# A change to a kernel

A Trainium2 kernel in raw Bass. Each change is traced through the code before it is run; then its result is given, and at the end why.

## The inputs

From the reference program:

~~~python
D_MODEL = 1024
BATCH = 1
SEQ = 1024
DEPTH = 1
N_MIXERS = 4
RMS_EPS = 1e-6
Q_BLOCK = 128
SSD_D_INNER = 2 * D_MODEL
SSD_HEAD_DIM = 64
SSD_HEADS = SSD_D_INNER // SSD_HEAD_DIM
SSD_GROUPS = 8
SSD_HEADS_PER_GROUP = SSD_HEADS // SSD_GROUPS
SSD_STATE = 128
SSD_CONV = 4
SSD_CHUNK = 128
SSD_CONV_DIM = SSD_D_INNER + 2 * SSD_GROUPS * SSD_STATE
SSD_IN_DIM = SSD_D_INNER + SSD_CONV_DIM + SSD_HEADS
SB_HEAD_DIM = 64
SB_HEADS = D_MODEL // SB_HEAD_DIM
LRU_WIDTH = 1408
LRU_BLOCKS = 16
LRU_BLOCK_DIM = LRU_WIDTH // LRU_BLOCKS
LRU_CONV = 4
LRU_C = 8.0
DIFF_HEAD_DIM = 64
DIFF_HEADS = D_MODEL // (2 * DIFF_HEAD_DIM)
ROPE_THETA = 10000.0
MOE_GROUPS = 4
MOE_EXPERTS_PER_GROUP = 8
MOE_EXPERTS = MOE_GROUPS * MOE_EXPERTS_PER_GROUP
MOE_TOP_K = 2
MOE_FF = 512
MOE_ROW_BLOCK = 128
kernel_name = 'hybrid_ssd_stickbreak_rglru_diffattn_hmoe'
~~~

The reference program's inputs, by name, type and shape:

~~~text
x: float32 [1, 1024, 1024]
positions: int32 [1, 1024]
norm_mix: float32 [1, 1024]
norm_ffn: float32 [1, 1024]
ssd_w_in: float32 [1, 1024, 6176]
ssd_conv_w: float32 [1, 4, 4096]
ssd_conv_b: float32 [1, 4096]
ssd_dt_bias: float32 [1, 32]
ssd_a_log: float32 [1, 32]
ssd_d: float32 [1, 32]
ssd_norm: float32 [1, 2048]
ssd_w_out: float32 [1, 2048, 1024]
sb_w_in: float32 [0, 1024, 3072]
sb_w_out: float32 [0, 1024, 1024]
lru_w_in: float32 [0, 1024, 2816]
lru_conv_w: float32 [0, 4, 1408]
lru_conv_b: float32 [0, 1408]
lru_w_rg: float32 [0, 16, 88, 88]
lru_b_rg: float32 [0, 16, 88]
lru_w_ig: float32 [0, 16, 88, 88]
lru_b_ig: float32 [0, 16, 88]
lru_lambda: float32 [0, 1408]
lru_w_out: float32 [0, 1408, 1024]
diff_w_in: float32 [0, 1024, 3072]
diff_q_norm: float32 [0, 64]
diff_k_norm: float32 [0, 64]
diff_lam_q1: float32 [0, 64]
diff_lam_k1: float32 [0, 64]
diff_lam_q2: float32 [0, 64]
diff_lam_k2: float32 [0, 64]
diff_sub_norm: float32 [0, 128]
diff_w_out: float32 [0, 1024, 1024]
moe_w_group: float32 [1, 1024, 4]
moe_b_group: float32 [1, 4]
moe_w_expert: float32 [1, 1024, 32]
moe_b_expert: float32 [1, 32]
moe_w_gate: float32 [1, 32, 1024, 512]
moe_w_up: float32 [1, 32, 1024, 512]
moe_w_down: float32 [1, 32, 512, 1024]
~~~

## The kernel

This version passes the check below. Parts that the changes do not touch are left out, as marked.

~~~python
from contextlib import ExitStack
import concourse.bass as bass
from concourse import mybir
ALU = mybir.AluOpType
ACT = mybir.ActivationFunctionType
AX = mybir.AxisListType
F32 = mybir.dt.float32
F32R = mybir.dt.float32r
I32 = mybir.dt.int32
U32 = mybir.dt.uint32
BF16 = mybir.dt.bfloat16
P = 128
# ... lines 13 to 91 left out
def mamba(nc, hacc, rt, weights, xg, spare, x, norm_w, w_in, conv_w, conv_b, dt_bias, a_log, d_skip, y_norm, w_out, acum_dram,
# ... lines 93 to 95 left out
    NT = T // P
# ... lines 97 to 102 left out
    with ExitStack() as ctx:
# ... lines 104 to 123 left out
        S = sb("S", [P, 2, GCH])
# ... lines 125 to 211 left out
        tcb_done = sem("tcb_done")
        btok_done = sem("btok_done")
        xdt_steps = sem("xdt_steps")
        cbm_done = sem("cbm_done")
# ... lines 216 to 258 left out
        def nxt(G, n=1):
# ... lines 260 to 262 left out
        def wait(eng, s, G, per, add):
            if G[0] is None and G[1] * per + add <= 0:
                return
            eng.wait_ge(s, val(G, per, add))
        def states(n):
            return n if n < NT else n - 1
# ... lines 269 to 477 left out
                    nc.gpsimd.tensor_tensor(rsx[:, k:k + 1], msx[:, k:k + 1], mhalf[:, k:k + 1], ALU.pow).then_inc(rs2_done, 1)
            def route_consts():
                g = nc.gpsimd
                exact = dict(allow_small_or_imprecise_dtypes=True)
                wait(pool, conv_steps, (None, LASTG), 32, 32)
                wait(pool, proj_done, (None, LASTG), NU, NU)
                g.memset(wraw[:, :, EG:8], 0.0).then_inc(table_consts, 1)
                g.memset(biasb[:, EG:8], -3e38).then_inc(table_consts, 1)
                g.iota(rt.iota_e[:], pattern=[[1, NE]], base=0, channel_multiplier=0, **exact).then_inc(table_consts, 1)
                g.iota(rt.place_no[:], pattern=[[1, P]], base=1, channel_multiplier=0, **exact).then_inc(table_consts, 1)
                g.iota(rt.token[:], pattern=[[P, NT]], base=-int(PADROW), channel_multiplier=1, **exact
                       ).then_inc(table_consts, 1)
                g.iota(group_of, pattern=[[1, EG], [0, EPG]], base=0, channel_multiplier=0, **exact).then_inc(table_consts, 1)
                g.memset(ones16, 1.0).then_inc(table_consts, 1)
                g.tensor_copy(tri16, tri[:]).then_inc(table_consts, 1)
                g.memset(xg[:], 0.0).then_inc(table_consts, 1)
            def router_weights():
                pool.wait_ge(router_loaded, 16 * 8)
                pool.wait_ge(table_consts, 9)
                nc.gpsimd.tensor_tensor(wr, wraw, nw2[:].unsqueeze(2).to_broadcast([P, KD, LGW]), ALU.mult).then_inc(wr_done, 1)
            groups(pool, body)
            root_h(NT - 1)
        @block.scalar
        def _(act):
            def tile_high(t, half):
                slot = half
                nc.scalar.activation(wh[:, t % 2, half * 4:half * 4 + 4, :],
                                     raw[:, slot, :].rearrange("p (k n) -> p k n", k=4), ACT.Copy).then_inc(w_hi, 1)
            def free_slot(G, t):
                wait(act, proj_done, G, NU, (-1, 0, 2, 4, 6, 8)[t])
            act.wait_ge(const_steps, 4)
            nc.scalar.activation(junk[:, 0:NT], mhalf[:], ACT.Square).then_inc(table_ready, 1)
            act.wait_ge(const_steps, 8)
            act.wait_ge(table_ready, 1)
            def square_x(i):
                act.wait_ge(x_loaded[i], 16)
                if i >= 1:
                    act.wait_ge(sumsq_done, i)
                nc.scalar.activation(junk, hacc[:, i, :], ACT.Square, accum_out=ssq[:, i:i + 1]).then_inc(sumsq_done, 1)
            square_x(0)
            square_x(1)
            for i in range(NT):
                if i + 2 < NT:
                    square_x(i + 2)
                for j in range(2):
                    act.wait_ge(xT_done, 2 * i + j + 1)
                    nc.scalar.activation(uTh[:, 4 * j:4 * j + 4, i * P:(i + 1) * P],
                                         tcb_ps[j][:], ACT.Copy).then_inc(uhi_done, 1)
                if i in (1, 2):
                    act.wait_ge(raw_loaded[i - 1], 16)
                    tile_high(0, i - 1)
                if i == 3:
                    act.wait_ge(wdt_loaded, 16)
                    nc.scalar.activation(wh[:, 1], wdt.rearrange("p (k n) -> p k n", k=KD), ACT.Copy).then_inc(wd_hi, 1)
            def copy_unit(G, i):
                t, half = UNITS[i]
                wait(act, conv_steps, G, 32, 4 * (i - 1))
                if half == 1:
                    wait(act, raw_copied, G, 8, i)
                    nc.scalar.activation(xr[:, 1, 0:3], xr[:, 0, HALF:HALF + 3], ACT.Copy).then_inc(halo_copied, 1)
                else:
                    wait(act, halo_copied, G, 4, t)
                wait(act, proj_done, G, NU, i + 1)
                nc.scalar.activation(xr[:, half, 3:3 + HALF], proj_ps[i % 2][:], ACT.Copy).then_inc(raw_copied, 1)
            def tanh_unit(G, i, par):
                t, half = UNITS[i]
                cols = slice(half * HALF, half * HALF + HALF)
                if t < 4:
                    wait(act, conv_steps, G, 32, 4 * (i + 1))
                    nc.scalar.activation(xbc[:, par, t, cols], v[:], ACT.Tanh).then_inc(tanh_done, 1)
                else:
                    wait(act, proj_done, G, NU, i + 1)
                    if half == 0:
                        wait(act, gate_steps, G, 24, -12)
                    nc.scalar.activation(zs[:, t - 4, cols], proj_ps[i % 2][:], ACT.Tanh, scale=0.5
                                         ).then_inc(tanh_done, 1)
            def exp_e(G, c):
                wait(act, sub_steps, G, 32, 4 * c + 4)
                e = E[:, c % 2].rearrange("p r l -> p (r l)")
                nc.scalar.activation(e, e, ACT.Exp).then_inc(exp_done, 1)
            def copy_b(G, c):
                if c == NT - 1:
                    return
                wait(act, tcb_done, G, NT, c + 1)
                wait(act, st_mm, G, NT - 1, states(c - 1))
                nc.scalar.activation(btok[:, c % 2, :], tcb_ps[c % 2][:, 2, :], ACT.Copy).then_inc(btok_done, 1)
            def gated(G, k):
                wait(act, gate_steps, G, 24, 3 * k + 3)
                nc.scalar.activation(sq[:], ygf[:], ACT.Square).then_inc(sq_done, 1)
                for t in range(2):
                    nc.scalar.activation(y_high(G, k)[:, t, :], ygf[:, t, :], ACT.Copy, scale=nw[:, bass.ds(val(G, 2, t), 1)]
                                         ).then_inc(yhi_done, 1)
            def piece(G, what, place):
                n = FIRST_PIECES + place
                wait(act, raw_loaded[place % 2], G, 16 * CYCLE // 2, 16 * (n // 2 + 1))
                if what == "wo":
                    j = place - (0 if is_last(G) else 2)
                    nc.scalar.activation(woh[:, j // 2, (j % 2) * 512:(j % 2) * 512 + 512], raw[:, place % 2, :],
                                         ACT.Copy).then_inc(w_hi, 1)
                else:
                    H = nxt(G, 2) if place >= CYCLE else nxt(G)
                    free_slot(H, what)
                    tile_high(what, place % 2)
            def step_sizes():
                act.wait_ge(dt_steps, 3)
                nc.scalar.activation(tmp[2], tmp[2], ACT.Exp, scale=-1.0).then_inc(dt_act, 1)
                act.wait_ge(consts_loaded, 16 * 6)
                nc.scalar.activation(alogb[:], alogb[:], ACT.Exp).then_inc(dt_act, 1)
                act.wait_ge(dt_steps, 4)
                nc.scalar.activation(tmp[4], tmp[3], ACT.Ln).then_inc(dt_act, 1)
            def decays():
                flat = "p g c r -> p (g c r)"
                act.wait_ge(cum_mm, 2)
                nc.scalar.activation(acum[:].rearrange(flat), y_ps[:, 0, :], ACT.Copy).then_inc(cum_act, 1)
                nc.scalar.activation(eac[:].rearrange(flat), y_ps[:, 0, :], ACT.Exp).then_inc(cum_act, 1)
                nc.scalar.activation(dch[:].rearrange(flat), y_ps[:, 1, :], ACT.Exp).then_inc(cum_act, 1)
            def row_sums():
                flat = "p g c r -> p (g c r)"
                for j in range(2):
                    act.wait_ge(acT_mm, 2)
                    nc.scalar.activation(acs[:, j, :], st_ps[:, 0, j * P:(j + 1) * P], ACT.Copy).then_inc(acT_sb, 1)
                act.wait_ge(dt_steps, 15)
                nc.scalar.activation(dst[:].rearrange(flat), tmp[1], ACT.Exp).then_inc(cum_act, 1)
            G0 = (None, 0)
            for i in range(10):
                t, half = UNITS[i]
                if i == 8:
                    act.wait_ge(cum_act, 4)
                if t < 4:
                    copy_unit(G0, i)
                if i == 0:
                    for j in range(2):
                        act.wait_ge(dt_mm, j + 1)
                        nc.scalar.activation(dtc[:, j * HALF:(j + 1) * HALF], out_ps[j][:], ACT.Copy).then_inc(dtc_done, 1)
                    for p in range(2):
                        act.wait_ge(raw_loaded[p], 32)
                        tile_high(1, p)
                if i == 1:
                    step_sizes()
                if i == 2:
                    decays()
                if i == 3:
                    row_sums()
                tanh_unit(G0, i, 0)
                if half == 0 and t < 4:
                    act.wait_ge(proj_done, 2 * t + 2)
                    for q in (0, 1):
                        act.wait_ge(raw_loaded[q], 16 * (t + 3))
                        tile_high(t + 2, q)
                if i == 6:
                    exp_e(G0, 0)
            copy_b(G0, 0)
            exp_e(G0, 1)
            copy_b(G0, 1)
            tanh_unit(G0, 10, 0)
            for place in (0, 1):
                act.wait_ge(raw_loaded[place], 16 * (FIRST_PIECES // 2 + 1))
                act.wait_ge(proj_done, 11)
                tile_high(0, place)
            def body(G):
                plan, early, late = steps(G)
                last = is_last(G)
                prev_b = None
                for c in range(1, 9):
                    k = c - 1
                    if prev_b is not None and prev_b[1] < 8:
                        copy_unit(*prev_b)
# ... lines 645 to 717 left out
        def _(dve):
# ... lines 719 to 758 left out
                    vec.tensor_tensor(uTl[:, 4 * j:4 * j + 4, cols], tcb_ps[j][:],
                                      uTh[:, 4 * j:4 * j + 4, cols].bitcast(F32), ALU.subtract).then_inc(ulo_done, 1)
            channel_consts()
            count = [0]
            def link(ins):
                count[0] += 1
                ins.then_inc(dt_steps, 1)
                dve.wait_ge(dt_steps, count[0])
            def gcr(ap):
                return ap.rearrange("p (g c r) -> p g c r", g=GROUPS, c=NT)
            def step_sizes():
                dve.wait_ge(dtT_mm, 2)
                b4 = dtb[:].rearrange("p (g r) -> p g r", g=GROUPS)
                for c in range(NT):
                    ins = vec.tensor_tensor(gcr(tmp[0])[:, :, c], tcb_ps[c // 4][:, c % 4, P - NH:P].rearrange("p (g r) -> p g r", g=GROUPS),
                                            b4, ALU.add)
                    if c < NT - 1:
                        ins.then_inc(halved, 1)
                count[0] += 1
                ins.then_inc(dt_steps, 1)
                dve.wait_ge(dt_steps, 1)
                dve.wait_ge(halved, 5 + NT - 1)
                link(vec.tensor_scalar(tmp[1], tmp[0], 0.0, None, ALU.max))
                link(vec.scalar_tensor_tensor(tmp[2], tmp[0], -1.0, tmp[0], ALU.mult, ALU.max))
                dve.wait_ge(dt_act, 1)
                link(vec.tensor_scalar(tmp[3], tmp[2], 1.0, None, ALU.add))
                link(vec.tensor_scalar(tmp[5], tmp[3], -1.0, None, ALU.add))
                link(vec.tensor_scalar(tmp[6], tmp[5], 0.0, None, ALU.is_equal))
                link(vec.tensor_tensor(tmp[5], tmp[5], tmp[6], ALU.add))
                link(vec.reciprocal(tmp[5], tmp[5]))
                dve.wait_ge(dt_act, 3)
                link(vec.tensor_tensor(tmp[4], tmp[4], tmp[6], ALU.add))
                link(vec.tensor_tensor(tmp[4], tmp[4], tmp[5], ALU.mult))
                link(vec.tensor_tensor(tmp[4], tmp[4], tmp[2], ALU.mult))
                dflat = dtT[:].rearrange("p g c r -> p (g c r)")
                link(vec.tensor_tensor(dflat, tmp[4], tmp[1], ALU.add))
                link(vec.tensor_scalar(alogb[:], alogb[:], -1.0, None, ALU.mult))
                a4 = alogb[:].rearrange("p (g r) -> p g r", g=GROUPS)
                for g in range(GROUPS):
                    ins = vec.tensor_tensor(gcr(tmp[7])[:, g], dtT[:, g], a4[:, g:g + 1, :].to_broadcast([P, NT, R]), ALU.mult)
                    if g < GROUPS - 1:
                        ins.then_inc(halved, 1)
                dve.wait_ge(halved, 5 + NT - 1 + GROUPS - 1)
                link(ins)
            def decay_to_end():
                dve.wait_ge(cum_act, 3)
                link(vec.tensor_tensor(tmp[1], y_ps[:, 1, :], acum[:].rearrange("p g c r -> p (g c r)"), ALU.subtract))
            def conv_unit(G, i):
                t, half = UNITS[i]
                wait(dve, raw_copied, G, 8, i + 1)
                prev = i - 1 if i else -5
                wait(dve, unit_final, G, NU, prev + 1)
                n = 4 * i
                tile = (G, 2, t) if t < 2 else (G, 1, 2 * GROUPS + (t - 2) * GROUPS)
                def w(k):
                    return cw[:, k, bass.ds(val(*tile), 1)]
                vec.tensor_scalar(v[:], xr[:, half, 3:3 + HALF], w(3), w(4), ALU.mult, ALU.add
                                  ).then_inc(conv_steps, 1)
                for k in (2, 1, 0):
                    wait(dve, conv_steps, G, 32, n + 3 - k)
                    vec.scalar_tensor_tensor(v[:], xr[:, half, k:k + HALF], w(k), v[:], ALU.mult, ALU.add
                                             ).then_inc(conv_steps, 1)
            def final_unit(G, i, par):
                t, half = UNITS[i]
                cols = slice(half * HALF, half * HALF + HALF)
                wait(dve, tanh_done, G, NU, i + 1)
                if t < 4:
                    dst, src = xbc[:, par, t, cols], v[:]
                else:
                    dst, src = zs[:, t - 4, cols], proj_ps[i % 2][:]
                vec.scalar_tensor_tensor(dst, dst, 1.0, src, ALU.add, ALU.mult).then_inc(unit_final, 1)
            def sub_e(G, c):
                wait(dve, e_loaded[c % 2], G, 16 * NT // 2, 16 * (c // 2 + 1))
                a = pick(acum, G) if c < 8 else pick(acum, nxt(G))
                for r in range(R):
                    e = E[:, c % 2, r, :]
                    vec.tensor_scalar(e, e, a[:, 0, c % 8, r:r + 1], 0.0, ALU.subtract, ALU.min).then_inc(sub_steps, 1)
            def spread(tab, G, c):
                H = G if c < 8 else nxt(G)
                return pick(tab, H)[:, 0, c % 8, :].unsqueeze(2).to_broadcast([P, R, HEAD_DIM])
# ... lines 839 to 848 stand in the diff
                                  spread(dtT, G, c), ALU.mult).then_inc(xdt_steps, 1)
                wait(dve, m_done, G, NT, c)
                vec.tensor_tensor(cbm[:], tp[:, 3, :], tri[:], ALU.mult).then_inc(cbm_done, 1)
                if c == NT - 1:
                    return
                wait(dve, xdt_steps, G, 2 * NT - 1, c + 1 + states(c))
                wait(dve, st_mm, G, NT - 1, states(c - 1))
                vec.tensor_tensor(heads(xds[:, c % 2, :]), heads(xdt[:, c % 2, :]), spread(dst, G, c), ALU.mult
                                  ).then_inc(xdt_steps, 1)
            def make_m(G, c):
                wait(dve, exp_done, G, NT, c + 1)
                wait(dve, cbm_done, G, NT, c + 1)
                cb = cbm[:].unsqueeze(1).to_broadcast([P, R, P])
                vec.tensor_tensor(E[:, c % 2], E[:, c % 2], cb, ALU.mult).then_inc(m_done, 1)
            def y_and_state(G, c):
                wait(dve, y_mm, G, NT, c + 1)
                wait(dve, yT_done, G, NT, c)
                if c % NT == 0:
                    vec.tensor_copy(ysb[:], y_ps[:, 1, :]).then_inc(y_steps, 1)
                else:
                    vec.tensor_tensor(heads(ysb[:]), heads(y_ps[:, 0, :]), spread(eac, G, c), ALU.mult).then_inc(y_steps, 1)
                    wait(dve, y_steps, G, 2 * NT - 1, sums(c) + 1)
                    vec.tensor_tensor(ysb[:], ysb[:], y_ps[:, 1, :], ALU.add).then_inc(y_steps, 1)
                if c == NT - 1:
                    return
                new = S[:, (c + 1) % 2, :]
                wait(dve, st_mm, G, NT - 1, states(c + 1))
                if c % NT == 0:
                    vec.tensor_copy(new, st_ps[:, 0, :]).then_inc(s_steps, 1)
                    return
                wait(dve, s_steps, G, 2 * NT - 3, updates(c))
                vec.tensor_tensor(heads(new), heads(S[:, c % 2, :]), spread(dch, G, c), ALU.mult).then_inc(s_steps, 1)
                wait(dve, s_steps, G, 2 * NT - 3, updates(c) + 1)
                vec.tensor_tensor(new, new, st_ps[:, 0, :], ALU.add).then_inc(s_steps, 1)
            def gate(G, k):
                par = G[1] % 2
                cols = slice(k * P, k * P + P)
                wait(dve, yT_done, G, NT, k + 1)
                for t in range(2):
                    vec.scalar_tensor_tensor(ygf[:, t, :], xbc[:, par, t, cols], dsk[:, bass.ds(val(G, 2, t), 1)],
                                             st_ps[:, 1, t * P:(t + 1) * P], ALU.mult, ALU.add).then_inc(gate_steps, 1)
                wait(dve, gate_steps, G, 24, 3 * k + 2)
                wait(dve, unit_final, G, NU, 10 if k < 4 else 12)
                vec.tensor_tensor(ygf[:], ygf[:], zs[:, :, cols], ALU.mult).then_inc(gate_steps, 1)
            def gated_low(G, k):
                wait(dve, yhi_done, G, 2 * NT, 2 * k + 2)
                for t in range(2):
                    vec.scalar_tensor_tensor(y_low(G, k)[:, t, :], ygf[:, t, :], nw[:, bass.ds(val(G, 2, t), 1)],
                                             y_high(G, k)[:, t, :].bitcast(F32), ALU.mult, ALU.subtract).then_inc(ylo_done, 1)
            def mean_square(G, k):
                wait(dve, stat_mm, G, NT, k + 1)
                vec.tensor_scalar(ms[:, k % 2:k % 2 + 1], mean_square_place(G, k), 1.0 / (4 * GCH), EPS, ALU.mult, ALU.add
                                  ).then_inc(ms_done, 1)
            def add_h(G, k, n):
                j = 1 - n
                wait(dve, rstd_done, G, NT, k + 1)
                wait(dve, out_mm, G, 2 * NT, 2 * k + n + 1)
                h = hacc[:, k, j * 512:(j + 1) * 512]
                vec.scalar_tensor_tensor(h, out_ps[j][:], rstd[:, k % 2:k % 2 + 1], h, ALU.mult, ALU.add
                                         ).then_inc(h_steps, 1)
            G0 = (None, 0)
            for i in range(10):
                if UNITS[i][0] < 4:
                    conv_unit(G0, i)
                if i == 6:
                    sub_e(G0, 0)
                final_unit(G0, i, 0)
                if i == 0:
                    step_sizes()
                if i == 2:
                    decay_to_end()
            prep(G0, 0)
            make_m(G0, 0)
            sub_e(G0, 1)
            prep(G0, 1)
            y_and_state(G0, 0)
            make_m(G0, 1)
            final_unit(G0, 10, 0)
            def body(G):
                plan, early, late = steps(G)
# ... lines 929 to 1063 left out
        def _(pe):
# ... lines 1065 to 1093 left out
            def tcb(G, c):
# ... lines 1095 to 1099 left out
                wait(pe, btok_done, G, NT - 1, states(c - 1))
# ... lines 1101 to 1103 left out
                nc.tensor.matmul(out[:, 3, :], xbc[:, par, 2, cols], xbc[:, par, 3, cols], start=True, stop=True
                                 ).then_inc(tcb_done, 1)
            def scan(G, c):
# ... lines 1107 to 1118 left out
                wait(pe, xdt_steps, G, 2 * NT - 1, c + 2 + states(c))
                wait(pe, btok_done, G, NT - 1, states(c) + 1)
# ... lines 1121 to 1311 left out
    NT = T // P
# ... lines 1313 to 1399 left out
        def wait(eng, s, p, b, per, add):
            if p[0] is None and val(p, b, per, add) <= 0:
                return
            eng.wait_ge(s, val(p, b, per, add))
# ... lines 1404 to 1846 left out
~~~

## The check

Each version is built for the chip and then run in the instruction-level simulator with its race detector on. The run must end, and the outputs must be finite and agree with the reference within bounds. A version can fail by a data race, a semaphore race, a deadlock, NaN or inf, wrong values, a read of memory that it has not written, or a refusal by the build. The simulator fills memory that was never written with NaN and refuses most reads of bytes that still belong to an earlier tile.

## Change 1, to the kernel above

~~~diff
--- before.py
+++ after.py
@@ -839,10 +839,7 @@
             def heads(ap):
                 return ap.rearrange("p (r q) -> p r q", r=R)
             def prep(G, c):
-                if c == NT - 1:
-                    wait(dve, tcb_done, G, NT, c + 1)
-                else:
-                    wait(dve, btok_done, G, NT - 1, states(c) + 1)
+                wait(dve, tcb_done, G, NT, c + 1)
                 wait(dve, y_mm, G, NT, c - 1)
                 tp = tcb_ps[c % 2]
                 vec.tensor_tensor(heads(xdt[:, c % 2, :]), heads(tp[:, 0:2, :].rearrange("p t q -> p (t q)")),
~~~

### Trace

1. The diff has one hunk, in `prep(G, c)` on the vector queue. The branch on `c == NT - 1` goes. Every trip now uses `wait(dve, tcb_done, G, NT, c + 1)`, and the wait on `btok_done` at `states(c) + 1` is gone. Touched: `tcb_ps[c % 2]` (PSUM), semaphores `tcb_done` and `btok_done`. No shape, slot or buffer changes.

2. Counts of the new wait. NT = 1024/128 = 8. `tcb` ends with `.then_inc(tcb_done, 1)` once per c, eight per group. c = 0 waits for 1, c = 3 for 4, c = 7 for 8; c = 8 waits for 8G+9, which is the next group's first block. Except at c = 7, these are the values `copy_b` also uses. A hang from the new value does not arise, since the old `btok_done` increment itself stood behind `tcb_done` at c + 1.

3. Is the data DVE reads complete? `prep` reads `tp[:, 0:2, :]` for `xdt` and `tp[:, 3, :]` for `cbm`. The increment sits on the matmul writing `out[:, 3, :]`, the last piece printed in `tcb`. The Trainium skill's TensorE page says matmuls complete in program order, so earlier pieces in that queue have landed too. No stale value comes from this side.

4. Does DVE use `btok`? In the printed lines it does not: `xdt`, `cbm` and `xds` come from `tp`, `dtT`, `dst` and `tri`. PE's `scan` keeps `wait(pe, btok_done, G, NT - 1, states(c) + 1)` itself, so the matmul that consumes `btok` does not lean on DVE having waited. Values stay right in that respect.

5. Is the reuse of `tcb_ps[c % 2]` by PE still held? `tcb(G, c)` waits for `btok_done` at `states(c - 1)`: for c = 2 that is 1, so ScalarE's read of block 0 is finished before block 2 is written. DVE's reads end with `cbm_done`; the PE wait covering those is among the lines left out, and the change does not alter it. The slot waits inside `prep` remain: `y_mm` for `xdt`, `m_done` for `cbm`, `st_mm` for `xds`.

6. What else did the removed wait order? ScalarE runs `nc.scalar.activation(btok[:, c % 2, :], tcb_ps[c % 2][:, 2, :], ACT.Copy).then_inc(btok_done, 1)`. That reads piece 2 of the same tile from which DVE reads pieces 0, 1 and 3. The pieces are 128 columns wide and there are four: 4 * 128 * 4 = 2048 bytes per partition for fp32, the full size of one bank. The tile's allocation is left out, but its four-piece indexing with fp32 use fits exactly one bank, all 128 partitions.

7. Are those two reads ordered by anything else? At c = 0, ACT issues `tanh_unit(G0, 9, 0)` and then `copy_b(G0, 0)`, which waits for `tcb_done` 1. DVE issues `final_unit(G0, 9, 0)`, which waits for `tanh_done` 10, then `prep(G0, 0)`, now waiting for `tcb_done` 1 as well. The tanh precedes the copy on ACT, so it gives no edge from the copy to DVE. Nothing makes ACT wait for `xdt_steps` or `cbm_done` either.

8. At c = 1, DVE issues `sub_e(G0, 1)`, then `prep(G0, 1)`. ACT's `exp_e(G0, 1)` waits for `sub_steps` 8, then copies block 1. DVE can therefore be in its `tp` reads (256 and 128 columns) when ACT finishes the 512-element exponent and starts its 128-column copy. Both hold only `tcb_done` 2. The overlap is plausible in time, not merely unordered.

9. At c = 7, `copy_b` returns at once, so no second reader exists. That is why the old branch could use `tcb_done` only there. For c = 0 to 6 the old wait put DVE after the ACT read.

10. Do two reads matter, with disjoint columns? The skill's PSUM page says two different engines on one bank and quadrant at once raise `PSUM_COLLISION`, ScalarE read against VectorE read included, even at disjoint columns. This suspicion stands.

11. Forecast: counts, data completeness and slot reuse hold; the remaining fault is the unordered ACT and DVE access to one bank of `tcb_ps[c % 2]`, open from the first blocks. It should be reported as a bank conflict. The uncertainty is whether the detector counts a read against a read.

Verdict before the run: it fails with a data race (chance of passing: 24 in 100).

### Result

The version failed with a data race.

~~~text
PsumBankConflict: PSUM bank conflict (core 0): DVE READ(tcb0) and the earlier Activation READ(tcb0) both use PSUM bank 2, partitions 0-31, and nothing orders them: the earlier instruction is Activation instruction #73 and engine DVE is only synchronized with Activation instructions through #72.
Prior Instruction I-1187 : ACT Activation wait:S[tcb_done]>=1 out=[dt.float32@btok_set:[[256, 128], [1, 128]]] in=[dt.float32@tcb0_set+256:[[512, 128], [1, 128]], 0, 1, 0] func=ActivationFunctionType.Copy  update:S[btok_done]++1
Current Instruction I-2389 : DVE TensorTensor wait:S[tcb_done]>=1 out=[dt.float32@xdt_set:[[512, 128], [1, 256]]] in=[dt.float32@tcb0_set:[[512, 128], [1, 256]], dt.float32@dtT_set:[[256, 128], [1, 4], [0, 64]]] op=AluOpType.mult  update:S[xdt_steps]++1
~~~

## Why change 1 failed

Another version passed the same check. Against the failing version:

~~~diff
--- before.py
+++ after.py
@@ -558,7 +558,7 @@
             def copy_b(G, c):
                 if c == NT - 1:
                     return
-                wait(act, tcb_done, G, NT, c + 1)
+                wait(act, cbm_done, G, NT, c + 1)
                 wait(act, st_mm, G, NT - 1, states(c - 1))
                 nc.scalar.activation(btok[:, c % 2, :], tcb_ps[c % 2][:, 2, :], ACT.Copy).then_inc(btok_done, 1)
             def gated(G, k):
~~~

The removed line `wait(dve, btok_done, G, NT - 1, states(c) + 1)` was what put the vector engine's reads of `tcb_ps[c % 2]` after ScalarE's `copy_b` read of piece 2 of the same tile. With `wait(dve, tcb_done, G, NT, c + 1)` both engines start from the same increment. The message shows it at c = 0: I-1187 (Activation, `tcb0_set+256`) and I-2389 (DVE, `tcb0_set`) both wait `tcb_done` >= 1, both touch bank 2, and DVE is synchronized with Activation only through #72, while the copy is #73.

The rule is stated by the message and by the Trainium skill's PSUM page: two engines may not access one bank and quadrant at once, reads against reads and disjoint columns included.

The passing version restores an order in the other direction. `copy_b` now waits `cbm_done` at c + 1, which `prep` increments on its second and last read of `tp`; the `xdt` read precedes it on the in-order vector queue. That cures the conflict rather than hiding it.

A chip would be harmed if the two reads overlapped: the page measured the collision error and wrong data for colliding ScalarE and VectorE reads. Whether they overlap here in time is not run.

The trace in hindsight. Steps 6 to 10 decided it: one full bank, a second reader, no edge between the two, and the rule for reads against reads. Step 9 explains why the old branch spared c = 7. Step 5 rested partly on the left-out PE waits, and step 6 inferred the tile's size from its indexing; the message's partition step of 512 fp32 agrees with 2048 bytes. The doubt in step 11, "whether the detector counts a read against a read", is settled: it does. Step 8's overlap in time at c = 1 stays not run; the message names c = 0.

To carry over. When a wait on one reader's semaphore is replaced by a wait on the producer's, check whether the old wait also kept two engines' reads of one PSUM bank apart, even on disjoint columns.
